# A change to a kernel

A Trainium2 kernel in Tile. Each change is traced through the code before it is run; then its result is given, and at the end why.

## The inputs

From the reference program:

~~~python
D_MODEL = 1024
BATCH = 1
SEQ = 512
DEPTH = 2
GRID_W = 64
CTX_LEN = 256
EPS = 1e-6
N_Q_HEADS = 8
N_KV_HEADS = 2
HEAD_DIM = 64
Q_PER_KV = N_Q_HEADS // N_KV_HEADS
ATTN_WIDTH = N_Q_HEADS * HEAD_DIM
KV_WIDTH = N_KV_HEADS * HEAD_DIM
Q_BLOCK = 128
ROPE_THETA = 10000.0
POOL_WINDOWS = (2, 4, 8, 16)
POOL_GROUP = 128
POOL_WIDTH = POOL_GROUP * len(POOL_WINDOWS)
SG_GROUPS = 4
SG_GROUP_WIDTH = 128
SG_CHUNK = 128
SG_WIDTH = SG_GROUPS * SG_GROUP_WIDTH
CONV_WIDTH = 512
CONV_K = 3
EVEN_IN = ATTN_WIDTH + 2 * KV_WIDTH + POOL_WIDTH
ODD_IN = 2 * SG_WIDTH + 3 * CONV_WIDTH
MIX_WIDTH = ATTN_WIDTH + POOL_WIDTH
N_GROUPS = 4
EXPERTS_PER_GROUP = 4
N_EXPERTS = N_GROUPS * EXPERTS_PER_GROUP
TOP_K = 2
D_EXPERT = 256
kernel_name = 'hybrid_diffusion_attn_pool_sgmlp_conv_hmoe'
~~~

The reference program's inputs, by name, type and shape:

~~~text
x: float32 [1, 512, 1024]
c: float32 [1, 1024]
ctx: float32 [1, 256, 1024]
c_ctx: float32 [1024]
mod_w: float32 [2, 1024, 6144]
mod_b: float32 [2, 6144]
norm1_g: float32 [2, 1024]
norm2_g: float32 [2, 1024]
even_w_in: float32 [1, 1024, 1280]
q_gain: float32 [1, 64]
k_gain: float32 [1, 64]
pool_w: float32 [1, 4, 128, 128]
pool_scale: float32 [1, 512]
even_w_out: float32 [1, 1024, 1024]
odd_w_in: float32 [1, 1024, 2560]
sg_gain: float32 [1, 4, 128]
sg_w: float32 [1, 4, 128, 128]
sg_b: float32 [1, 4, 128]
conv_w: float32 [1, 3, 1, 512]
odd_w_out: float32 [1, 1024, 1024]
router_g_w: float32 [2, 1024, 4]
router_g_b: float32 [2, 4]
router_e_w: float32 [2, 1024, 16]
router_e_b: float32 [2, 16]
w_gate: float32 [2, 16, 1024, 256]
w_up: float32 [2, 16, 1024, 256]
w_down: float32 [2, 16, 256, 1024]
~~~

## The kernel

This version passes the check below. Parts that the changes do not touch are left out, as marked.

~~~python
from contextlib import ExitStack
import numpy as np
import concourse.bass as bass
import concourse.bacc as bacc
import concourse.tile as tile
from concourse import mybir
from concourse.bass_utils import run_bass_kernel_spmd
F32 = mybir.dt.float32
F32R = mybir.dt.float32r
BF16 = mybir.dt.bfloat16
I32 = mybir.dt.int32
AF = mybir.ActivationFunctionType
# ... lines 13 to 15 left out
ENG = mybir.EngineType
D = 1024
SEQ = 512
CTX = 256
NT = SEQ // 128
KT = D // 128
# ... lines 22 to 25 left out
NE = 16
DE = 256
# ... lines 28 to 31 left out
HALF = D // 2
ORD = [4 * (u % 4) + u // 4 for u in range(NE)]
# ... lines 34 to 46 left out
def shape_constants():
# ... lines 48 to 58 left out
    rows = (pos // 64).astype(np.float32)[:, None] * inv
    cols = (pos % 64).astype(np.float32)[:, None] * inv
    rc = np.concatenate([np.cos(rows), np.cos(rows), np.cos(cols), np.cos(cols)], 1).astype(np.float32)
    rs = np.concatenate([-np.sin(rows), np.sin(rows), -np.sin(cols), np.sin(cols)], 1).astype(np.float32)
# ... lines 63 to 104 left out
def lay_out(i):
# ... lines 106 to 134 left out
    gu = np.stack([f["w_gate"], f["w_up"]], 3)
    gu = gu.reshape(2, NE, 2, 4, 128, 2, 2, DE // 2).transpose(0, 1, 2, 4, 3, 6, 5, 7)
    out["wgu"] = np.ascontiguousarray(gu).reshape(2 * NE * 2 * 128, 4 * 2 * DE)
# ... lines 138 to 141 left out
WE, WR, WS = (32, 20), (0, 0, 20), (12, 24)
# ... lines 143 to 151 left out
AH, G2, G3 = 3, 2, 4
PL = SEQ + 16
class Builder:
# ... lines 155 to 171 left out
    def pool(self, es, name, bufs=1, **kw):
        return es.enter_context(self.tc.tile_pool(name=name, bufs=bufs, reuse_waits="tile", **kw))
# ... lines 174 to 185 left out
    def layer(self, l):
        with ExitStack() as mx:
# ... lines 188 to 191 left out
            with es:
                self.raw2 = self.pool(es, f"raw2_{l}", bufs=RAW2, side="right")
                self.R = self.pool(es, f"rt{l}", side="right")
# ... lines 195 to 201 left out
    def fill(self, n=1):
        while n > 0 and self.fillers:
            try:
                next(self.fillers[0])
                n -= 1
            except StopIteration:
                self.fillers.pop(0)
# ... lines 209 to 217 left out
    def raw_any(self, src):
# ... lines 219 to 233 left out
        if GATE <= self.nraw <= RAW1 + RAW2 + RAW3 + 2:
            self.tc.add_manual_dep(self.last_load, self.gather[1].name,
# ... lines 236 to 238 left out
    def split(self, src):
# ... lines 240 to 242 left out
        self.last_hi = nc.scalar.copy(hi, src).ins
        nc.vector.tensor_tensor(lo, src, hi.bitcast(F32), op=ALU.subtract)
        return hi, lo
    def split_to(self, hi, lo, src):
        nc = self.nc
        nc.scalar.copy(hi, src)
# ... lines 249 to 282 left out
    def setup(self):
# ... lines 284 to 301 left out
        self.s1 = [k.tile([128, KT, 2], F32, name=f"s1_{l}") for l in range(2)]
        self.sh1 = [k.tile([128, KT, 2], F32, name=f"sh1_{l}") for l in range(2)]
        self.recI = k.tile([128, NT, 2], BF16, name="recI")
        for t in range(NT):
            nc.gpsimd.memset(self.recI[:, t, 0:1], 256.0 * t - OOB)
# ... lines 307 to 310 left out
        self.gather = {}
# ... lines 312 to 314 left out
    def table(self, func):
        t = self.sm.tile([128, 1], F32, name="tbl", bufs=1)
        self.nc.scalar.activation(t, self.ident[:, 0:1], func)
    def warm(self, n, after=None, sync=False, out=None):
        kind = mybir.DependencyClass.Sync if sync else mybir.DependencyClass.NoSync
        for _ in range(n):
            m = self.nc.tensor.matmul(self.ada if out is None else out, self.ones_b, self.ones_b[:, None, :].to_broadcast([128, 4, 128]),
                                      start=True, stop=True).ins
            if after is not None:
                self.tc.add_manual_dep(m, after.name, mybir.DependencyInfo(kind, mybir.DependencyReason.DATA),
                                       reason="clock")
                after = None
# ... lines 327 to 340 left out
    def front_end(self, l, fq):
# ... lines 342 to 344 left out
        nc.scalar.copy(row, self.ada[:, :256])
# ... lines 346 to 351 left out
        for m in range(M):
            nc.vector.tensor_tensor(self.s1[l][:, fs, m], cp[:, :, 1, m], col("bsc"), op=ALU.add)
            nc.vector.scalar_tensor_tensor(self.s1[l][:, fs, m], self.s1[l][:, fs, m], 1.0, col("n1"),
                                           op0=ALU.add, op1=ALU.mult)
            nc.vector.tensor_tensor(self.sh1[l][:, fs, m], cp[:, :, 0, m], col("bsh"), op=ALU.add)
    def ahead(self, loads, n=2):
# ... lines 358 to 363 left out
    def adaln_front(self, l):
        loads = [lambda n=n: self.raw(self.i["modw"][l, 0, n]) for n in range(8)]
        for n, w in self.ahead(loads):
# ... lines 367 to 370 left out
    def adaln_back(self, l):
# ... lines 372 to 374 left out
        for n, w in self.ahead(loads):
# ... lines 376 to 387 left out
    def router_parts(self, l, row, j0):
# ... lines 389 to 394 left out
        if j0 == 0:
            nc.vector.tensor_tensor(rw, rw, cp[:, :, :, None].to_broadcast([128, 2, 4, 20]), op=ALU.mult)
# ... lines 397 to 400 left out
        for kt in range(KT):
            nc.tensor.matmul(ps, col[:, kt // 4, kt % 4:kt % 4 + 1].to_broadcast([128, 128]), rw[:, kt // 4, kt % 4],
                             start=(kt == 0), stop=(kt == KT - 1))
        nc.vector.tensor_tensor(self.cb[l], ps, self.V("rb", 20 * l, 20 * l + 20), op=ALU.add)
    def adaln_back_dve(self, l):
        nc = self.nc
        scv = self.sc.rearrange("p (k m) -> p k m", m=2)
        steps = [(G, hf, kp) for G in (1, 2) for hf in range(2) for kp in range(4)]
        def load(G, hf, kp):
            src = self.i["modw"][l, G, 2 * kp:2 * kp + 2, :, hf * 1024:(hf + 1) * 1024]
            return self.raw(src.rearrange("k p n -> p k n")).rearrange("p (k n) -> p k n", k=2)
        def finish(G, hf, acc):
            for j in range(2):
                r = 32 * (2 * hf + j)
                nc.tensor.matmul(self.ada[r:r + 1], self.C("iota", 1, 2), acc[:, j * 512:(j + 1) * 512],
                                 start=True, stop=True, tile_position=(0, r))
            if hf == 0:
                nc.gpsimd.dma_start(self.modb.rearrange("(j r) n -> j r n", r=32)[:, 0], self.i["modb"][l, G - 1])
            if hf:
# ... lines 420 to 425 left out
        for n, w in self.ahead([lambda a=a: load(*a) for a in steps], AHD):
            G, hf, kp = steps[n]
            if kp == 0:
                acc = self.ad.tile([128, 1024], F32, name="acc", bufs=2)
            for k in range(2):
                s = scv[:, 2 * kp + k, 0:1]
                if kp == k == 0:
                    nc.scalar.activation(acc, w[:, k], AF.Copy, scale=s)
                else:
                    nc.vector.scalar_tensor_tensor(acc, w[:, k], s, acc, op0=ALU.mult, op1=ALU.add)
            if kp == 3:
                late.append((n + LAG, (G, hf, acc)))
            if late and late[0][0] <= n:
                finish(*late.pop(0)[1])
            yield
        for _ in range(LAG):
            yield
        while late:
            finish(*late.pop(0)[1])
# ... lines 445 to 455 left out
    def bcasts(self, eng=None):
        for nm in ("g1", "s2", "sh2"):
            self.bcast(nm, self.bcp, eng)
    def bcast(self, nm, pool, eng=None):
        t = pool.tile([128, D], F32, name="bc_" + nm)
        G, j = {"g1": (0, 0), "sh2": (0, 2), "s2": (1, 0)}[nm]
        src = self.rowd[self.l, G:G + 1, j:j + 2].rearrange("a j n -> a (j n)")
        (eng or self.nc.gpsimd).dma_start(t, src.to_broadcast([128, D]))
# ... lines 464 to 473 left out
    def normed(self, srcs, pool):
        ss = [self.row_ss(s, pool) for s in srcs]
        rs = [self.sm.tile([128, 1], F32, name="rstd", bufs=4) for _ in srcs]
# ... lines 477 to 479 left out
        for _ in range(4):
            link(next(steps[0]))
        for t in range(len(srcs)):
            for _ in range(4):
                link(next(steps[t]))
                if t + 1 < len(srcs):
                    link(next(steps[t + 1]))
# ... lines 487 to 490 left out
    def mod_T(self, xns, l, m, hi, lo, kt, ps, tmp, act=False, after=None):
# ... lines 492 to 495 left out
        s, b = self.s1[l][:, kt, m:m + 1], self.sh1[l][:, kt, m:m + 1]
        a = nc.scalar.activation(hi[:, kt, :], ps, AF.Identity, bias=b, scale=s).ins
# ... lines 498 to 500 left out
        if act:
            nc.scalar.activation(full, ps, AF.Identity, bias=b, scale=s)
# ... lines 503 to 518 left out
    def dense_tok(self, raws, aT, pp, toks=range(NT)):
# ... lines 520 to 529 left out
    def dense_feat(self, raws, aT, pp):
        outs = [pp.tile([128, 512], F32, name="acc", bufs=self.nacc) for _ in range(4)]
# ... lines 532 to 542 left out
    def rope_tables(self, T, n):
        a = T.tile([128, NT, HD], F32, name=f"ra_{n}")
        b = T.tile([128, NT, HD], F32, name=f"rb_{n}")
        for d, c, g in ((a, "rc", n + "g"), (b, "rs", n + "gs")):
            self.nc.gpsimd.tensor_tensor(d, self.C(c).rearrange("p (t d) -> p t d", t=NT),
                                         self.V(g)[:, None, :].to_broadcast([128, NT, HD]), op=ALU.mult)
        return a, b
    def even_mixer(self):
        nc, tc, i = self.nc, self.tc, self.i
        with ExitStack() as es:
# ... lines 553 to 558 left out
            with ExitStack() as e1:
# ... lines 560 to 565 left out
                qs = [pp.tile([128, 512], F32, name="acc", bufs=4) for _ in range(NT)]
                with ExitStack() as e2:
# ... lines 568 to 570 left out
                    with ExitStack() as e3:
# ... lines 572 to 580 left out
                        with tc.issue_after(self.last_sq):
                            nc.scalar.dma_start(self.cst, i["cst"][:, C_FIRST:])
                            self.table(AF.Exp)
                        nc.gpsimd.tensor_copy(self.tri_b, self.C("tri"))
                        nc.gpsimd.tensor_scalar(self.recI[:, :, 1], self.C("pcol").to_broadcast([128, NT]), 2.0, None, op0=ALU.mult)
# ... lines 586 to 598 left out
                        self.warm(WS[0], self.x_load[1], True, qs[3])
# ... lines 600 to 602 left out
                        self.warm(WS[1], None, True, qs[3])
                        for f in range(4):
# ... lines 605 to 611 left out
                            else:
                                rk = self.rope_kv(kv, NT, 2, kT, vst, pp, K)
                                next(rk)
                            for k4, h, l in self.chunk(wq[f // 2], f % 2, 4):
                                kt = 4 * (f // 2) + k4
# ... lines 617 to 619 left out
                    for t in range(NT):
                        nc.scalar.copy(qsb[:, t], qs[t])
# ... lines 622 to 625 left out
                    ps = [pp.tile([128, 512], F32, name="acc", bufs=4) for _ in range(4)]
                    def pproj(c, c2):
                        for k4, h, l in self.chunk(wp[c], c2, 4):
                            kt = 4 * c + k4
# ... lines 630 to 642 left out
                    for t in range(2):
                        r = self.row_rstd(cx[:, t], Q, "rp_s", 2)
                        nc.scalar.activation(cx[:, t], cx[:, t], AF.Copy, scale=r)
# ... lines 646 to 657 left out
                    next(rc)
                    rq = self.rope_q(qsb, qtab, qT, pp, Q)
                    next(rq)
                    pproj(1, 0)
                    self.fill(2)
                    next(rk, None)
                    rc.send((None, Q))
                    next(rc, None)
                    for _ in range(4):
                        next(rq)
                    pproj(1, 1)
                    self.fill(2)
                    for _ in rq:
                        pass
                    pT = []
                    for g in range(4):
# ... lines 674 to 677 left out
                        nc.scalar.copy(pt[:, o + 8:o + 8 + SEQ], ps[g])
# ... lines 679 to 683 left out
    def rms_rope(self, xn, nt, nh, tab, T):
        nc = self.nc
        bh = lambda v: v[:, :, None, :].to_broadcast([128, nt, nh, v.shape[-1]])
# ... lines 687 to 695 left out
    def rope_q(self, qsb, tab, qT, pp, T):
# ... lines 697 to 705 left out
        for t in range(NT):
            x = qsb[:, t].rearrange("p (o h d) -> p o h d", o=1, h=NH)
            nc.vector.tensor_tensor(x, x, r[:, None, t * NH:(t + 1) * NH, None].to_broadcast([128, 1, NH, HD]), op=ALU.mult)
# ... lines 709 to 715 left out
            for g in range(2):
# ... lines 717 to 720 left out
                nc.vector.tensor_copy(q, ps) if g else nc.scalar.copy(q, ps)
            yield
    def rope_kv(self, kv, nt, kc0, kT, vst, pp, K):
# ... lines 724 to 732 left out
        nc.vector.tensor_tensor(xn, k, r.rearrange("p (t h) -> p t h", h=2)[:, :, :, None].to_broadcast([128, nt, 2, HD]), op=ALU.mult)
        self.split_to(vst[:, kc0:kc0 + nt, :, 0:HD], vst[:, kc0:kc0 + nt, :, HD:], v)
        tab, T = yield
        if tab is None:
            nc.gpsimd.tensor_tensor(xn, xn, self.V("kg")[:, None, None, :].to_broadcast([128, nt, 2, HD]), op=ALU.mult)
# ... lines 738 to 742 left out
        for t0 in range(0, nt, 2):
            st = self.wsp.tile([128, 1024], F32R, name="wl").rearrange("p (t h q a d) -> p t h q a d", t=2, h=2, q=2, a=2)
            xt = x[:, t0:t0 + 2]
            for dd in range(2):
                nc.scalar.copy(st[:, :, :, 0, dd], xt)
                nc.vector.tensor_tensor(st[:, :, :, 1, dd], xt, st[:, :, :, 0, dd].bitcast(F32), op=ALU.subtract)
            for t in range(2):
# ... lines 750 to 754 left out
                nc.scalar.copy(kT[:, :, :, kc * 128:(kc + 1) * 128], ps)
    def attn(self, qT, kT, vst, pT):
        nc = self.nc
        with ExitStack() as e1:
            pp = self.opp = self.pool(self.mx, "at_ps", space=PSUM)
            S = self.pool(e1, "at_s", bufs=2)
            st = {}
            def scores(h, t):
                sp = pp.tile([128, 1024], F32, name="sp", bufs=2)
                kv = h // 4
                for a, b in ((0, 512), (512, NKEY)):
                    for p in range(2):
                        nc.tensor.matmul(sp[:, a:b], qT[:, h, t * 128:(t + 1) * 128], kT[:, kv, p, a:b],
                                         start=(p == 0), stop=(p == 1))
                mx = self.sm.tile([128, 1], F32, name="mx", bufs=4)
                st["last"] = nc.vector.tensor_reduce(mx, sp[:, :NKEY], axis=AX.X, op=ALU.max).ins
                nb = self.sm.tile([128, 1], F32, name="nb", bufs=4)
                nc.vector.tensor_scalar(nb, mx, -0.125, None, op0=ALU.mult)
                pe = S.tile([128, NKEY], F32, name="pe")
                if t % 2 == 0:
                    st["sm", h, t // 2] = self.sm.tile([128, 2], F32, name="psum", bufs=4)
                nc.scalar.activation(pe, sp[:, :NKEY], AF.Exp, bias=nb, scale=0.125,
                                     accum_out=st["sm", h, t // 2][:, t % 2:t % 2 + 1])
                st["pe", h, t] = pe
            def transp(h, t):
                pe = st.pop(("pe", h, t))
                if t % 2 == 0:
                    st["p", h, t // 2] = tuple(S.tile([128, NKC, 256], F32R, name=n) for n in ("ph", "pl"))
# ... lines 783 to 791 left out
            def values(h, tt):
                kv = h // 4
                ph, pl = st.pop(("p", h, tt))
# ... lines 795 to 798 left out
                os = S.tile([128, 256], F32, name="os")
                nc.scalar.copy(os, po[:, :256])
                ri = self.sm.tile([128, 2], F32, name="ri", bufs=4)
                nc.vector.reciprocal(ri, st.pop(("sm", h, tt)))
# ... lines 803 to 805 left out
                if h % 2 == 0:
                    st["otm"] = S.tile([128, 2, 2, HD], F32, name="otm")
                otm = st["otm"]
                nc.vector.tensor_tensor(otm[:, :, h % 2], ov, ri[:, :, None].to_broadcast([128, 2, HD]), op=ALU.mult)
# ... lines 810 to 817 left out
            for j in range(n + 3):
# ... lines 819 to 831 left out
                if j in (19, 22, 25, 28):
                    self.pooling((j - 19) // 3, pT, poolw, pp, st["last"])
        self.fill_all()
    def pooling(self, g, pT, poolw, pp, after):
# ... lines 836 to 845 left out
        with self.tc.issue_after(after):
# ... lines 847 to 858 left out
        nc.scalar.activation(self.mixpool[:, 0, g], ps, AF.Copy, scale=s)
        nc.vector.scalar_tensor_tensor(self.mixpool[:, 1, g], ps, s, self.mixpool[:, 0, g].bitcast(F32),
                                       op0=ALU.mult, op1=ALU.subtract)
    def odd_mixer(self):
        nc, tc, i = self.nc, self.tc, self.i
        with ExitStack() as e1:
# ... lines 865 to 876 left out
            if WE[0]:
                self.warm(WE[0])
                self.warm(WE[1], self.h_load, True)
# ... lines 880 to 886 left out
            with tc.issue_after(self.last_sq):
                self.table(AF.Exp)
            sgw = T.tile([128, 512], F32, name="sgw")
            sgbt = T.tile([128, 512], F32, name="sgb")
            with tc.issue_after(self.last_sq):
# ... lines 892 to 902 left out
            for t in range(NT):
                v = T.tile([128, 4, 128], F32, name="vn", bufs=NT)
                nc.vector.tensor_tensor(v, vs[t].rearrange("p (g c) -> p g c", g=4),
                                        r[:, 4 * t:4 * t + 4, None].to_broadcast([128, 4, 128]), op=ALU.mult)
# ... lines 907 to 910 left out
            for g in range(4):
# ... lines 912 to 914 left out
                nc.vector.scalar_tensor_tensor(sT[:, g].rearrange("p (n c) -> p n c", n=4), ps, self.V("sgg", g, g + 1),
                                               sgb[:, g, None, :].to_broadcast([128, 4, 128]), op0=ALU.mult, op1=ALU.add)
# ... lines 917 to 919 left out
            for g in range(4):
                nc.scalar.copy(z[:, g, 1:1 + SEQ], hs[g])
# ... lines 922 to 926 left out
            for g in range(4):
                zc = T.tile([128, SEQ], F32, name="zc", bufs=2)
                nc.scalar.activation(zc, z[:, g, 0:SEQ], AF.Copy, scale=cw[:, 0, g:g + 1])
# ... lines 930 to 940 left out
    def op_acc(self):
        t = self.opp.tile([128, 1024], F32, name="sp", bufs=2)
        return [t[:, 0:512], t[:, 512:1024]]
    def op_load(self, wname, half):
        ws = {c: self.raw(self.i[wname][half, c]) for c in (1, 0)}
        return [lambda c=c, c2=c2: [(4 * c + k, h, lo) for k, h, lo in self.chunk(ws[c], c2, 4)] for c, c2 in self.ORDER]
# ... lines 947 to 956 left out
    def out_proj(self, wname, l):
        nc, tc = self.nc, self.tc
        R = self.R
        self.td = self.dr.tile([2 * SEQ, HALF], F32, name=f"td{l}")
        self.acc = self.out.rearrange("s (h d) -> (s h) d", h=2) if l == 1 else self.dr.tile([2 * SEQ, HALF], F32, name="hd")
# ... lines 962 to 966 left out
        g2 = self.bc["g2"] = R.tile([128, HALF], F32, name="bc_g2")
        for j in range(2):
            (nc.scalar if G2Q else nc.gpsimd).dma_start(g2[64 * j:64 * j + 64], self.rowd[l, 1, 2 + j:3 + j].to_broadcast([64, HALF]))
# ... lines 970 to 973 left out
        with ExitStack() as es:
            S = self.pool(es, f"op{l}")
# ... lines 976 to 980 left out
            def logits(src, half, dst):
                ps = pp.tile([128, 512], F32, name="tp", bufs=2).rearrange("p (k n) -> p k n", k=4)
                for k4 in range(4):
                    nc.tensor.transpose(ps[:, k4], src[:, k4 * 128:(k4 + 1) * 128], self.ident)
                tT = S.tile([128, 4, 128], F32, name="tT", bufs=2)
                nc.scalar.copy(tT, ps)
                def products():
                    for k4 in range(4):
                        kt = 4 * half + k4
                        m = nc.tensor.matmul(dst, tT[:, k4], rw[:, kt], start=False, stop=(kt == KT - 1),
# ... lines 991 to 993 left out
            def scaled(t, half):
                cs = slice(half * 512, (half + 1) * 512)
                if not half:
                    us[t] = S.tile([128, D], F32, name="u", bufs=3)
                return nc.vector.tensor_tensor(us[t][:, cs], self.h[:, t, cs], self.bc["s2"][:, cs], op=ALU.mult).ins
            def update(y, t, half):
                cs = slice(half * 512, (half + 1) * 512)
                z = S.tile([128, 512], F32, name="yo", bufs=2)
                nc.vector.tensor_tensor(z, y, self.bc["g1"][:, cs], op=ALU.mult)
                (nc.gpsimd if half == 0 else nc.vector).tensor_tensor(self.h[:, t, cs], self.h[:, t, cs], z, op=ALU.add)
                last = scaled(t, half) if half or t < 2 else None
                junk = S.tile([128, 512], BF16, name="junk")
                nc.scalar.activation(junk, self.h[:, t, cs], AF.Square, accum_out=ssq[:, half, t:t + 1])
                if half:
                    nc.scalar.dma_start(accv[t], self.h[:, t])
                return last
# ... lines 1010 to 1024 left out
            def store(t, r, cut=0, q=None):
# ... lines 1026 to 1028 left out
                if cut < D:
                    nc.scalar.activation(u[:, cut:], u[:, cut:], AF.Copy, scale=r)
# ... lines 1031 to 1038 left out
            for t in range(2):
                update(y0[t], t, 0)
            ya = self.op_acc()
            for n in range(4):
                chs.append(w1[n]())
                proj(ya, chs[n], (0, 1), 4, 3)
                if n < 2:
                    update(y0[2 + n], 2 + n, 0)
                if parts:
                    parts.pop(0)()
                parts.append(tr(n, 0))
            for t in (0, 1):
                update(ya[t], t, 1)
            yb = [None, None] + self.op_acc()
            late = []
            for n in (3, 2, 1, 0):
# ... lines 1055 to 1059 left out
                if n == 3:
                    parts.pop(0)()
                    parts += [tr(0, 1), tr(1, 1)]
                    ra = rstd(0)
                if n == 2:
                    parts.pop(0)()
                    parts.pop(0)()
# ... lines 1067 to 1071 left out
            for t in (2, 3):
                for ch in late:
                    proj(yb, ch, (t,), 2, 5)
                if t == 2:
                    last = update(yb[t], t, 1)
                else:
                    with tc.issue_after(last):
                        update(yb[t], t, 1)
                m = tr(t, 1)()
                rb[t], last_rs = rstd1(t)
                if t == 2:
                    with tc.issue_after(last):
                        scaled(3, 0)
                store(t, rb[t], CUT[t - 2], nc.scalar if t - 2 in SQ else None)
            self.warm(WR[0], m)
            with tc.issue_after(last_rs):
                for t in (2, 3):
                    lgs(t, rb[t])
    def moe(self, l):
        nc = self.nc
        with ExitStack() as es:
            R = self.R = self.pool(es, f"mt{l}")
            self.raw3 = self.pool(es, f"raw3_{l}", bufs=RAW3) if RAW3 else None
            self.nraw = 0
            self.gbuf = [R.tile([128, 2, HALF], F32, name=f"gath{j}") for j in range(GB)]
# ... lines 1097 to 1104 stand in the diff
                accv = self.acc.rearrange("(t p h) d -> t p (h d)", p=128, h=2)
                for t in range(NT):
                    ld = nc.sync.dma_start(self.h[:, t], accv[t]).ins
                    self.behind_adds(ld)
                    if not t:
                        self.h_load = ld
    def route(self, R, pp):
        nc = self.nc
        v = nc.vector
        T3 = lambda nm: R.tile([128, NT, 4], F32, name=nm)
        T2 = lambda nm: R.tile([128, NT], F32, name=nm)
        T4 = lambda nm, dt=F32: R.tile([128, NT, 4, 4], dt, name=nm)
        f = lambda z: z.rearrange("p t g e -> p t (g e)")
# ... lines 1118 to 1124 stand in the diff
            n = 4 - d
            last = 5 * (n - 1) + 1
            v.tensor_tensor(bt[:, :, d:d + last:5], e[:, :, d:4], e[:, :, 0:n], op=ALU.is_gt)
            v.tensor_tensor(bt[:, :, 4 * d:4 * d + last:5], e[:, :, 0:n], e[:, :, d:4], op=ALU.is_ge)
        rk = R.tile([128, NT, 5, 4], F32, name="rk")
        v.tensor_reduce(rk.rearrange("p t g e -> p (t g) e"), bt.rearrange("p a (i j) -> p a i j", j=4), axis=AX.X, op=ALU.add)
        ohg = T3("ohg")
        v.tensor_scalar(ohg, rk[:, :, 0], 0.0, None, op0=ALU.is_equal)
        re = rk[:, :, 1:5]
        gb = ohg[:, :, :, None].to_broadcast([128, NT, 4, 4])
        Ab, E1, E2 = T4("Ab", BF16), T4("E1"), T4("E2")
        v.scalar_tensor_tensor(Ab, re, 1.5, gb, op0=ALU.is_lt, op1=ALU.mult)
        A = f(Ab)
        pos = pp.tile([128, 512], F32, name="hp")[:, :(NT + 1) * NE].rearrange("p (t e) -> p t e", e=NE)
        for t in range(NT + 1):
            for s in range(t):
# ... lines 1141 to 1143 left out
        pa = R.tile([128, NT, NE], F32, name="pa")
        v.tensor_tensor(pa, pos[:, 0:NT], A, op=ALU.mult)
        cnt = R.tile([128, NE], F32, name="cnt")
        v.tensor_copy(cnt, pos[:, NT])
        self.warm(WR[1], m.ins)
        yield pa, rec, cnt
# ... lines 1150 to 1159 left out
        v.tensor_tensor(eg, g, gmx[:, :, None].to_broadcast([128, NT, 4]), op=ALU.subtract)
# ... lines 1161 to 1176 left out
        v.tensor_copy(rec[:, :, :, 2], tE(f(Wt)))
        v.tensor_tensor(wr, tE(f(Wt)), rec[:, :, :, 2], op=ALU.subtract)
        v.tensor_copy(rec[:, :, :, 3], wr)
        v.tensor_tensor(wq, wr, rec[:, :, :, 3], op=ALU.subtract)
        v.tensor_copy(rec[:, :, :, 4], wq)
        yield
    def route_extra(self, R, tb):
        nc, v = self.nc, self.nc.vector
        cnt = tb["cnt"]
# ... lines 1186 to 1188 left out
        for th in (256.0, 384.0):
            v.tensor_scalar(tmp, cnt, th, None, op0=ALU.is_gt)
# ... lines 1191 to 1200 left out
        xid = self.C("xid")[:, :, None].to_broadcast([128, NX, NE])
        v.tensor_tensor(selx, cb[:, None, 0:NE].to_broadcast([128, NX, NE]), xid, op=ALU.is_le)
        v.tensor_tensor(selt, cb[:, None, 1:NE + 1].to_broadcast([128, NX, NE]), xid, op=ALU.is_gt)
        v.tensor_tensor(selx, selx, selt, op=ALU.mult)
        off = R.tile([128, NX, NE], F32, name="off")
        v.tensor_tensor(off, xid, cb[:, None, 0:NE].to_broadcast([128, NX, NE]), op=ALU.subtract)
        v.tensor_scalar(off, off, -128.0, -128.0, op0=ALU.mult, op1=ALU.add)
        xe = R.tile([128, NX], F32, name="xe")
        v.tensor_tensor(selt, selx, self.C("iota", 0, NE)[:, None, :].to_broadcast([128, NX, NE]), op=ALU.mult)
# ... lines 1210 to 1212 left out
        tb.update(selx=selx, off=off, xe=xe, nx=nx)
    def onehot(self, pos, b, pool):
        oh = pool.tile([128, NT, 2, 64], BF16, name="oh", bufs=4)
        io = self.C("iota", 1 + 64 * b, 65 + 64 * b)
        self.nc.vector.tensor_tensor(oh, io[:, None, None, :].to_broadcast([128, NT, 2, 64]),
                                     pos[:, :, None, None].to_broadcast([128, NT, 2, 64]), op=ALU.is_equal)
        return oh.rearrange("p t h s -> p t (h s)")
    def slots(self, oh, rec, ps, ids=True):
        n = ps.shape[-1]
        if ids:
            self.nc.tensor.matmul(ps, self.tri_b, self.oob[:, :n], start=True, stop=False)
        for t in range(NT):
            m = self.nc.tensor.matmul(ps, oh[:, t], rec[:, t], start=(t == 0 and not ids), stop=(t == NT - 1))
        return m.ins
    def decode_idx(self, ps, n, R, tag):
        idx = R.tile([128, n], I32, name="idx" + tag)
        with self.nc.allow_low_precision(reason="integers"):
            return idx, self.nc.vector.tensor_reduce(idx, ps[:, :, 0:2], axis=AX.X, op=ALU.add).ins
    def decode_w(self, ps, n, R, tag):
        w = R.tile([128, n], F32, name="w" + tag)
        self.nc.vector.tensor_reduce(w, ps, axis=AX.X, op=ALU.add)
        return w
    def experts(self, l, es):
        nc, tc = self.nc, self.tc
        R = self.R
        S = self.pool(es, f"mo{l}", bufs=2)
        pp = self.pool(es, f"mop{l}", space=PSUM)
        rt = self.route(R, pp)
        pa, rec, cnt = next(rt)
# ... lines 1242 to 1285 stand in the diff
            le = l * NE + ORD[u]
            ws = [self.raw_any(gui[(le * 2 + c) * 128:(le * 2 + c + 1) * 128]) for c in range(2)]
            ws.append(self.raw_any(dni[le * 128:(le + 1) * 128]))
            return ws
        def counts():
            c = R.tile([1, NE], I32, name="cnti")
            nc.vector.tensor_copy(c.rearrange("p (a b) -> p a b", a=4), cnt[0:1].rearrange("p (b a) -> p a b", a=4))
            regs = []
            for u in range(0, NE, 4):
                _, r = nc.values_load_multi_w_load_instructions(
                    c[0:1, u:u + 4], engines=[ENG.PE, ENG.Activation, ENG.DVE], min_val=0, max_val=SEQ,
                    skip_runtime_bounds_check_because="numbers of tokens")
                regs += r
            return regs
# ... lines 1300 to 1365 stand in the diff
    def rows(self, u, k, idx):
        self.gather[u] = self.nc.gpsimd.indirect_dma_start(out=self.gbuf[u % len(self.gbuf)][:, k], out_offset=None,
                                                           in_=self.td,
                                                           in_offset=bass.IndirectOffsetOnAxis(ap=idx, axis=0),
                                                           bounds_check=2 * SEQ - 1, oob_is_err=False).ins
    def unit_t(self, u, k, S, pp):
        nc = self.nc
        g = self.gbuf[u % len(self.gbuf)]
        tp = pp.tile([128, 4, 128], F32, name="tp", bufs=2)
        for c in range(4):
            nc.tensor.transpose(tp[:, c], g[:, k, c * 128:(c + 1) * 128], self.ident)
        tf = S.tile([128, 4, 128], F32, name="tf", bufs=3)
        nc.scalar.copy(tf[:, 0:2], tp[:, 0:2])
        nc.vector.tensor_copy(tf[:, 2:4], tp[:, 2:4])
# ... lines 1380 to 1398 stand in the diff
        nc.scalar.copy(hf, hp)
        return hf
    def down(self, hf, u, k, w, ws, pp):
        nc = self.nc
        yp = pp.tile([128, HALF], F32, name="yp", bufs=2)
        for j in range(2):
            for c in range(2):
                nc.tensor.matmul(yp[64 * c:64 * c + 64], hf[:, 64 * j:64 * j + 64],
                                 ws[2][:, j * 1024 + c * 512:j * 1024 + c * 512 + 512],
                                 start=(j == 0), stop=(j == 1), tile_position=(0, 64 * c), skip_group_check=True)
        nc.vector.scalar_tensor_tensor(self.ys[u % len(self.ys)][:, k], yp, w, self.bc["g2"], op0=ALU.mult, op1=ALU.mult)
    def add_rows(self, u, k, idx, after=None):
        tc = self.tc
        s = self.nc.gpsimd.indirect_dma_start(out=self.acc, out_offset=bass.IndirectOffsetOnAxis(ap=idx, axis=0),
                                              in_=self.ys[u % len(self.ys)][:, k], in_offset=None,
                                              bounds_check=2 * SEQ - 1, oob_is_err=False, compute_op=ALU.add).ins
        if after is not None:
            tc.add_manual_dep(s, after.name, mybir.DependencyInfo(mybir.DependencyClass.NoSync, mybir.DependencyReason.DATA),
                              reason="gathers first")
        if u < NE:
            g = u % 4
            for (v, kk), o in self.added.items():
                if v == u or v % 4 != g:
                    tc.declare_no_dep(s, o.name, reason="other rows")
                else:
                    self.wait_for(s, o)
        else:
            self.behind_adds(s)
        self.added[u, k] = s
    def wait_for(self, ins, before):
        self.tc.add_manual_dep(ins, before.name,
                               mybir.DependencyInfo(mybir.DependencyClass.Sync, mybir.DependencyReason.DATA),
                               reason="the same rows")
# ... lines 1432 to 1434 left out
    def extra_tables(self, l, x, tb, S, pp, tag):
        nc, v = self.nc, self.nc.vector
        R = self.R
        px = R.tile([128, NT, NE], F32, name="px")
        v.tensor_tensor(px, tb["pa"], tb["off"][:, x, None, :].to_broadcast([128, NT, NE]), op=ALU.add)
        v.tensor_tensor(px, px, tb["selx"][:, x, None, :].to_broadcast([128, NT, NE]), op=ALU.mult)
        pos = R.tile([128, NT], F32, name="posx")
        v.tensor_reduce(pos, px, axis=AX.X, op=ALU.add)
        rx = R.tile([128, NT, 3, NE], F32, name="rx")
        v.tensor_tensor(rx, tb["rec"][:, :, :, 2:5].rearrange("p e t c -> p t c e"),
                        tb["selx"][:, x, None, None, :].to_broadcast([128, NT, 3, NE]), op=ALU.mult)
        rr = R.tile([128, NT, 3], F32, name="rr")
        v.tensor_reduce(rr, rx, axis=AX.X, op=ALU.add)
        rb = R.tile([128, NT, 5], BF16, name="rrb")
        v.tensor_copy(rb[:, :, 2:5], rr)
        v.tensor_copy(rb[:, :, 0:2], self.recI)
        sp = pp.tile([128, 512], F32, name="hp")[:, :10].rearrange("p (e c) -> p e c", c=5)
        for k in range(2):
            self.slots(self.onehot(pos, k, S), rb, sp[:, k])
        idx, _ = self.decode_idx(sp, 2, R, "x" + tag)
        w = self.decode_w(sp[:, :, 2:5], 2, R, "x" + tag)
        wi = R.tile([128, 3], F32, name="wif")
        pc = self.C("pcol")
        for c in range(3):
            m, o = (256.0, l * NE * 256 + c * 128) if c < 2 else (128.0, l * NE * 128)
            v.scalar_tensor_tensor(wi[:, c:c + 1], tb["xe"][:, x:x + 1], m, pc, op0=ALU.mult, op1=ALU.add)
            v.tensor_scalar(wi[:, c:c + 1], wi[:, c:c + 1], float(o), None, op0=ALU.add)
        wii = R.tile([128, 3], I32, name="wii" + tag)
        v.tensor_copy(wii, wi)
        def load():
            ws = []
            for c in range(3):
                t = self.raw2.tile([128, 2048], F32, name="raw")
                src = self.i["wgu"] if c < 2 else self.i["wdn"]
                nc.gpsimd.indirect_dma_start(out=t, out_offset=None, in_=src,
                                             in_offset=bass.IndirectOffsetOnAxis(ap=wii[:, c:c + 1], axis=0),
                                             bounds_check=src.shape[0] - 1, oob_is_err=False)
                ws.append(t)
            return ws
        return [idx[:, k:k + 1] for k in range(2)], [w[:, k:k + 1] for k in range(2)], load
    def extras(self, l, tb, S, pp, x0):
        nc, tc = self.nc, self.tc
        _, regs = nc.values_load_multi_w_load_instructions(
            tb["nx"][0:1, 0:1], engines=list(mybir.ALL_ENGINES), min_val=0, max_val=NX,
            skip_runtime_bounds_check_because="the number of further blocks")
        with ExitStack() as es:
            for x in range(x0, NX):
                es.enter_context(tc.If(regs[0] > x))
                ids, w, load = self.extra_tables(l, x, tb, S, pp, "d")
                ws = load()
                for k in range(2):
                    self.rows(NE + x, k, ids[k])
                    gu = self.gu_new(pp)
# ... lines 1488 to 1494 stand in the diff
def kernel(**inputs):
    arrays = lay_out(inputs)
    nc = bacc.Bacc("TRN2", target_bir_lowering=False, num_devices=1)
    ins = {n: nc.dram_tensor(n, arrays[n].shape, mybir.dt.from_np(arrays[n].dtype), kind="ExternalInput").ap()
           for n in NAMES}
    out = nc.dram_tensor("out", (SEQ, D), F32, kind="ExternalOutput").ap()
    with tile.TileContext(nc) as tc:
        Builder(tc, ins, out).build()
    r = run_bass_kernel_spmd(nc, [{n: arrays[n] for n in NAMES}], core_ids=[0])
    return r.results[0]["out"].reshape(1, SEQ, D)
~~~

## The check

Each version is built for the chip and then run in the instruction-level simulator with its race detector on. The run must end, and the outputs must be finite and agree with the reference within bounds. A version can fail by a data race, a semaphore race, a deadlock, NaN or inf, wrong values, a read of memory that it has not written, or a refusal by the build. The simulator fills memory that was never written with NaN and refuses most reads of bytes that still belong to an earlier tile. Tile gives a tile its slot at its first write; tiles of one tag take their slots in the order in which the code first writes them, while other ready work may be reordered; a deadlock over slots is found when the kernel is built.

## Change 1, to the kernel above

~~~diff
--- before.py
+++ after.py
@@ -1097,8 +1097,6 @@
             for g in self.gbuf:
                 nc.scalar.activation(g.rearrange("p b d -> p (b d)"), self.h[:, 0], AF.Copy, scale=0.0)
             self.ys = [R.tile([128, 2, HALF], F32, name=f"ys{j}") for j in range(YS)]
-            for y in self.ys:
-                nc.gpsimd.memset(y, 0.0)
             self.added = {}
             self.experts(l, es)
             if l == 0:
@@ -1118,7 +1116,7 @@
         bE = lambda ap: ap[:, :, None].to_broadcast([128, NT, NE])
         tE = lambda z: z.rearrange("p t e -> p e t")
         rec = R.tile([128, NE, NT, 5], BF16, name="rec")
-        nc.gpsimd.tensor_copy(rec[:, :, :, 0:2], self.recI[:, None].to_broadcast([128, NE, NT, 2]))
+        nc.scalar.copy(rec[:, :, :, 0:2], self.recI[:, None].to_broadcast([128, NE, NT, 2]))
         bt = self.bt
         e = self.lg.rearrange("p t (g e) -> p (t g) e", e=4)
         for d in range(1, 4):
@@ -1242,44 +1240,46 @@
         tb = dict(pa=pa, rec=rec, cnt=cnt)
         gui, dni = self.i["wgu"], self.i["wdn"]
         ids, ws_, th, ws, gu, nrows = {}, {}, {}, {}, {}, {}
-        def table(n):
-            return pp.tile([128, 512], F32, name="hp")[:, :n * 10].rearrange("p (e c) -> p e c", c=5)
-        def group(a, b):
-            sp = table(b - a)
-            for u in range(a, b):
-                for k in range(2):
-                    self.slots(self.onehot(pa[:, :, ORD[u]], k, S), rec[:, ORD[u]], sp[:, 2 * (u - a) + k])
-            n = 2 * (b - a)
-            idx, _ = self.decode_idx(sp, n, R, str(a))
-            w = self.decode_w(sp[:, :, 2:5], n, R, str(a))
-            for u in range(a, b):
-                for k in range(2):
-                    j = 2 * (u - a) + k
-                    ids[u, k], ws_[u, k] = idx[:, j:j + 1], w[:, j:j + 1]
+        def table():
+            return pp.tile([128, 512], F32, name="hp")[:, :20].rearrange("p (e c) -> p e c", c=5)
+        pairs = [(u, k) for u in range(2) for k in range(2)]
+        ohs = {}
+        def onehots(a):
+            for u, k in pairs:
+                ohs[a + u, k] = self.onehot(pa[:, :, ORD[a + u]], k, S)
+        def group(a):
+            sp = table()
+            for u, k in pairs:
+                self.slots(ohs.pop((a + u, k)), rec[:, ORD[a + u]], sp[:, 2 * u + k])
+            idx, _ = self.decode_idx(sp, 4, R, str(a))
+            w = self.decode_w(sp[:, :, 2:5], 4, R, str(a))
+            for u, k in pairs:
+                j = 2 * u + k
+                ids[a + u, k], ws_[a + u, k] = idx[:, j:j + 1], w[:, j:j + 1]
         def first_group():
-            sp = table(2)
-            ohs = {}
-            for k in range(2):
-                for u in range(2):
+            sp = table()
+            order = [(0, 0), (1, 0), (0, 1), (1, 1)]
+            for n in range(5):
+                if n < 4:
+                    u, k = order[n]
+                    ohs[u, k] = self.onehot(pa[:, :, ORD[u]], k, S)
+                if n:
+                    u, k = order[n - 1]
                     j = 2 * u + k
-                    ohs[u, k] = oh = self.onehot(pa[:, :, ORD[u]], k, S)
-                    m = self.slots(oh, rec[:, ORD[u], :, 0:2], sp[:, j, 0:2])
+                    m = self.slots(ohs[u, k], rec[:, ORD[u], :, 0:2], sp[:, j, 0:2])
                     ids[u, k], last = self.decode_idx(sp[:, j:j + 1], 1, R, f"f{j}")
                     self.rows(u, k, ids[u, k])
-                    if k == 0 and u:
-                        self.warm(WR[2], m)
-                        th.update({(n, 0): self.unit_t(n, 0, S, pp) for n in range(2)})
-            with tc.issue_after(last):
-                next(rt)
+            self.warm(WR[2], m)
+            next(rt)
             for u in range(2):
-                for k in range(2):
-                    j = 2 * u + k
-                    self.slots(ohs[u, k], rec[:, ORD[u], :, 2:5], sp[:, j, 2:5], False)
+                th[u, 0] = self.unit_t(u, 0, S, pp)
+            return sp, last
+        def first_weights(sp):
+            for u, k in pairs:
+                self.slots(ohs.pop((u, k)), rec[:, ORD[u], :, 2:5], sp[:, 2 * u + k, 2:5], False)
             w = self.decode_w(sp[:, :, 2:5], 4, R, "f")
-            for u in range(2):
-                for k in range(2):
-                    ws_[u, k] = w[:, 2 * u + k:2 * u + k + 1]
-            return last
+            for u, k in pairs:
+                ws_[u, k] = w[:, 2 * u + k:2 * u + k + 1]
         def load(u):
             if u >= NE:
                 return xload[u - NE]()
@@ -1300,66 +1300,74 @@
         nst = STRAIGHT[l]
         n = NE + nst
         xload = {}
-        last = first_group()
-        ahead = 2
-        ws[0] = load(0)
-        with tc.issue_after(last):
+        with tc.manual_schedule(engines={ENG.PE, ENG.Activation, ENG.DVE}):
+            sp, last = first_group()
+            ahead = 2
+            ws[0] = load(0)
             gu[0] = self.gu_new(pp)
-            self.gu_half(gu[0], th[0, 0], ws[0], 0)
-            self.gu_half(gu[0], th.pop((0, 0)), ws[0], 1)
-        for u in range(n):
-            if u + 1 < n:
-                ws[u + 1] = load(u + 1)
-            if u == 0:
-                with tc.issue_after(last):
-                    regs = counts()
-                group(2, 6)
-            if u == G2:
-                group(6, 10)
-            if u == G3:
-                group(10, 16)
-            if u == 5:
-                with tc.issue_after(last):
+            for c in range(2):
+                self.gu_half(gu[0], th[0, 0], ws[0], c)
+            th.pop((0, 0))
+            first_weights(sp)
+            for y in self.ys:
+                nc.scalar.activation(y[:, 1], self.h[:, 0, :HALF], AF.Copy, scale=0.0)
+            onehots(2)
+            regs = counts()
+            for u in range(n):
+                if u + 1 < n:
+                    ws[u + 1] = load(u + 1)
+                sg = self.gated(gu[u], S)
+                if u % 2 == 0 and u + 2 < NE:
+                    group(u + 2)
+                if u == 6:
+                    for x in range(nst):
+                        (ids[NE + x, 0], ids[NE + x, 1]), (ws_[NE + x, 0], ws_[NE + x, 1]), xload[x] = self.extra_tables(l, x, tb, S, pp, str(x))
+                while ahead < min(n, u + AH + 1) and (ahead, 0) in ids:
+                    for k in range(2):
+                        self.rows(ahead, k, ids[ahead, k])
+                    ahead += 1
+                if u + 2 < n:
+                    th[u + 2, 0] = self.unit_t(u + 2, 0, S, pp)
+                more = u + 1 < n
+                if more:
+                    gu[u + 1] = self.gu_new(pp)
+                    self.gu_half(gu[u + 1], th[u + 1, 0], ws[u + 1], 0, 0, 2)
+                hf = self.hidden(sg, S, pp)
+                if more:
+                    self.gu_half(gu[u + 1], th[u + 1, 0], ws[u + 1], 0, 2, 4)
+                gu.pop(u)
+                def one():
+                    self.down(hf, u, 0, ws_[u, 0], ws[u], pp)
+                def rest(a, b):
+                    if more:
+                        self.gu_half(gu[u + 1], th[u + 1, 0], ws[u + 1], 1, a, b)
+                def both():
+                    t1 = self.unit_t(u, 1, S, pp)
+                    one()
+                    g1 = self.gu_new(pp)
+                    for c in range(2):
+                        self.gu_half(g1, t1, ws[u], c)
+                    s1 = self.gated(g1, S)
+                    rest(0, 2)
+                    h1 = self.hidden(s1, S, pp)
+                    rest(2, 4)
+                    self.down(h1, u, 1, ws_[u, 1], ws[u], pp)
+                if u < NE:
+                    with tc.If(regs[u] > 64) as cmp:
+                        both()
+                    with cmp.Else():
+                        one()
+                        rest(0, 4)
+                else:
+                    both()
+                th.pop((u + 1, 0), None)
+                ws.pop(u)
+                for k in range(2):
+                    self.add_rows(u, k, ids[u, k], self.gather[ahead - 1])
+                if u % 2 == 0 and u + 4 < NE:
+                    onehots(u + 4)
+                if u == 4:
                     self.route_extra(R, tb)
-            if u == 6:
-                for x in range(nst):
-                    (ids[NE + x, 0], ids[NE + x, 1]), (ws_[NE + x, 0], ws_[NE + x, 1]), xload[x] = self.extra_tables(l, x, tb, S, pp, str(x))
-            while ahead < min(n, u + AH + 1):
-                for k in range(2):
-                    self.rows(ahead, k, ids[ahead, k])
-                ahead += 1
-            if u + 2 < n:
-                th[u + 2, 0] = self.unit_t(u + 2, 0, S, pp)
-            if u + 1 < n:
-                gu[u + 1] = self.gu_new(pp)
-                self.gu_half(gu[u + 1], th[u + 1, 0], ws[u + 1], 0)
-            hf = self.hidden(gu.pop(u), S, pp)
-            def rest():
-                if u + 1 < n:
-                    self.gu_half(gu[u + 1], th[u + 1, 0], ws[u + 1], 1)
-            def one():
-                self.down(hf, u, 0, ws_[u, 0], ws[u], pp)
-            def both():
-                t1 = self.unit_t(u, 1, S, pp)
-                one()
-                g1 = self.gu_new(pp)
-                self.gu_half(g1, t1, ws[u], 0)
-                self.gu_half(g1, t1, ws[u], 1)
-                rest()
-                h1 = self.hidden(g1, S, pp)
-                self.down(h1, u, 1, ws_[u, 1], ws[u], pp)
-            if u < NE:
-                with tc.If(regs[u] > 64) as cmp:
-                    both()
-                with cmp.Else():
-                    one()
-                    rest()
-            else:
-                both()
-            th.pop((u + 1, 0), None)
-            ws.pop(u)
-            for k in range(2):
-                self.add_rows(u, k, ids[u, k], self.gather[ahead - 1])
         if l == 0:
             self.pre = [self.raws("wodd", g) for g in (1, 2)]
         self.extras(l, tb, S, pp, nst)
@@ -1380,19 +1388,22 @@
         return tf
     def gu_new(self, pp):
         return pp.tile([128, DE], F32, name="gu", bufs=2)
-    def gu_half(self, gu, tf, ws, c):
-        for k4 in range(4):
+    def gu_half(self, gu, tf, ws, c, a=0, b=4):
+        for k4 in range(a, b):
             for j in range(2):
                 self.nc.tensor.matmul(gu[64 * j:64 * j + 64], tf[:, k4, 64 * c:64 * c + 64],
                                       ws[c][:, k4 * 512 + j * 256:k4 * 512 + j * 256 + 256],
                                       start=(c == k4 == 0), stop=(c == 1 and k4 == 3), tile_position=(0, 64 * j),
                                       skip_group_check=True)
-    def hidden(self, gu, S, pp):
+    def gated(self, gu, S):
         nc = self.nc
         sg = S.tile([128, 128], F32, name="sg")
         nc.scalar.activation(sg, gu[:, 0:128], AF.Silu)
         hm = S.tile([128, 128], F32, name="hm")
         nc.vector.tensor_tensor(hm, gu[:, 128:256], sg, op=ALU.mult)
+        return hm
+    def hidden(self, hm, S, pp):
+        nc = self.nc
         hp = pp.tile([128, 512], F32, name="hp")[:, :128]
         nc.tensor.transpose(hp, hm, self.ident)
         hf = S.tile([128, 128], F32, name="hf")
@@ -1488,7 +1499,7 @@
                     tf = self.unit_t(NE + x, k, S, pp)
                     for c in range(2):
                         self.gu_half(gu, tf, ws, c)
-                    self.down(self.hidden(gu, S, pp), NE + x, k, w[k], ws, pp)
+                    self.down(self.hidden(self.gated(gu, S), S, pp), NE + x, k, w[k], ws, pp)
                     self.add_rows(NE + x, k, ids[k])
 NAMES = ["x", "ctx", "cst", "vec", "modw", "modb", "n2", "wq", "wkv", "wp", "woe", "wodd", "woo",
          "poolw", "sgw", "sgb", "rw", "wgu", "wdn"]
~~~

### Trace

**1. Hunks in order.**
- `moe`: drops the GpSimd memset of all of `ys`.
- `route`: the copy `recI` → `rec[..., 0:2]` (bf16, SBUF) moves from GpSimd to ScalarE.
- `experts`, helpers: `group(a)` covers two experts in 20 columns of PSUM tag `hp`. One-hots (tag `oh`, bufs=4) are built earlier by `onehots` and kept in `ohs`. `first_group` is reordered and `first_weights` is split off.
- `experts`, loop: wrapped in `manual_schedule` for PE, ACT, DVE. ScalarE zeroes `y[:, 1]`. `route_extra` moves to the end of u=4. The `rows` loop gains `(ahead, 0) in ids`.
- `gu_half` gains a k4 range; `hidden` splits into `gated` (SBUF tags `sg`, `hm`, bufs=2 from pool `S`) and `hidden` (tags `hp`, `hf`).
- `extras`: call adapted to the split.

**2. Removed memset of `ys`.** Is half 0 read unwritten? `add_rows(u, 0)` reads `ys[u % YS][:, 0]`. `one()` writes all 128 × 512 of it through `down(hf, u, 0, ...)`, in `both()` and in the `Else`. Half 1 is written by `down` only in `both()`. The activation with `scale=0.0` covers it before the loop, reading `self.h[:, 0, :HALF]`, shape [128, 512] like `y[:, 1]`. Its `h` values are the finite ones that `out_proj` stores, so 0 × h is 0. In `extras`, `down(..., k)` precedes `add_rows(..., k)`. Both halves have a writer.

**3. ScalarE copy into `rec`.** Values are `256t − OOB` and `2·pcol`, already bf16, so passing through fp32 returns them unchanged. Source is SBUF with a step-0 dimension; the output has three free dimensions, starts at offset 0 and is bf16 in SBUF. Both `recI` columns are written in `setup` and `even_mixer`. Legal and defined.

**4. `oh` slots.** `first_group` takes all four slots: (0,0), (1,0), (0,1), (1,1). Their last readers are the `first_weights` matmuls. Can `onehots(2)` on DVE wait for something behind it? Those matmuls need `rec[..., 2:5]`, written by `next(rt)` earlier on DVE, and on PE they follow `gu_half` and `unit_t`, whose DVE copies are also earlier. No cycle.
- u=0: `group(2)` pops four, `onehots(4)` refills.
- u=2: `group(4)`, `onehots(6)`.
- u=10: `group(12)`, `onehots(14)`.
- u=12: `group(14)`; 16 < 16 is false, no refill.
- u=6: `group(8)` empties the tag before `extra_tables` calls `onehot`, each consumed at once; `onehots(10)` follows.

At most four tiles are live, and each is read before its replacement is written.

**5. `hp` slot.** With no `bufs` given it has one bank: tp 2 + gu 2 + yp 2 + hp 1 = 7 of 8. Code order is `pos`, first `sp`, `group` table, `extra_tables` table, `hidden`. The first `sp` lives until `decode_w` in `first_weights`; between lie only `unit_t` (tp), `gu_half` (gu) and `warm`. The readers of `pos` printed are `pa` and `cnt`, before the first yield. Whether the left-out second part of `route` reads `pos` is not visible; the first `sp` was allocated before `next(rt)` before the change too. Each later `hp` tile is drained by a DVE or ACT instruction that precedes the next allocation.

**6. Written-bits in the first `sp`.** The Trainium skill, "PSUM — Partial Sum Buffer", states that a start matmul clears the bits of the whole bank on its quadrants but leaves data, and warns against two groups open in one bank. Groups j = 0, 2, 1, 3 each open with `start=True` and run t = 0..3 before the next `slots` call; program order on PE is fixed, and that page says matmuls complete in order. `first_weights` groups start at `t == 0` with `ids=False`, in columns 2:5, likewise sequential. `warm` writes `self.ada`, another tile. No group is interrupted.

**7. Split accumulation into `gu[u+1]`.** Order: c=0 k4 0–1, the `hidden` transpose, c=0 k4 2–3, then c=1 inside the branch. `start=(c == k4 == 0)` fires once per j, and j=0 and j=1 use partitions 0–63 and 64–127, different quadrants. The intervening starts go to hp, tp, yp and `g1`, each its own PSUM tile and bank. All eight (c, k4) pairs are issued in either branch: `rest(0,2)` plus `rest(2,4)`, or `rest(0,4)`. The sum is complete before `gated(gu[u+1])` on the next trip.

**8. `gu`, `hm`, `hf`, `tf` slots.**
- gu: `gated(gu[u])` ends gu[u] at the top of the trip; gu[u+1] takes the other slot and `g1` the freed one. `gated(g1)` frees it for gu[u+2].
- hm: one for `sg`, consumed by `hidden` before the If; one for `s1` inside. Two slots suffice.
- hf: `hf` is read by `one()`; `h1`'s takes the second slot.
- tf (3): at u=0, th[0] is finished by the pre-loop `gu_half`; th[1], th[2] and `t1` make three. At u=5, th[6], th[7], `t1`. th[u+1] is last read in `rest`, before trip u+1 allocates th[u+3].

**9. `rows` and `ids`.** AH = 3.
- u=0: `group(2)` gives ids 2, 3; ahead goes 2→4.
- u=1: limit 5, (4,0) absent, ahead stays; `unit_t(3)` has its rows.
- u=2: `group(4)`, limit 6, rows 4, 5, then `unit_t(4)`.
- u=12: rows 14, 15.
- u=13: limit min(n, 17), rows 16 if nst > 0; ids exist from u=6, after `route_extra` at the end of u=4.

Every `unit_t(u+2)` follows its gather, and `self.gather[ahead - 1]` exists. Can a gather overwrite a live `gbuf`? The limit `u + AH + 1` is unchanged and the new condition only delays gathers. The reach is u+3 against `unit_t(u, 1)`, and `first_group` touches buffers 0 and 1 only. `GB` is defined in left-out lines. The `NoSync` edge points at a gather already earlier in code.

**10. Removed `issue_after(last)` blocks.** They added ordering edges only; data waits come from tile accesses. `counts()` reads `cnt`, written before the first yield. `add_rows` and its waits between accumulating DMAs are untouched.

**11. `manual_schedule`.** The Trainium skill does not say what it does, nor how it treats `tc.If` inside it. Taken as code order on three engines, steps 4 to 8 show the slots of `oh`, `hp`, `gu`, `hm`, `hf` and `tf` released by an instruction earlier in code, so in-order queues cannot block in a ring over them. GpSimd and SP stay free. Weight slot counts `RAW*` are left out; the position of `load(u + 1)` in the trip is the same. SBUF change is small: `idx`/`w` tiles are per group, 16 bytes each.

**12. Weighing.** No printed line leads to a fault. The riskiest new access is `add_rows` reading `ys` without the full memset; `one()` in both branches and the `y[:, 1]` activation close it. Next is the held `oh` set, closed by `ohs.pop` in `group` ahead of each `onehots`. The remaining risk is in the builder: a refusal or slot deadlock under the fixed order, or a complaint about half 0 being written only inside branches. The version is expected to pass.

Verdict before the run: it passes the check (chance of passing: 69 in 100).

### Result

The version passed the check. It also gave the right result on a Trainium2 chip.

## Why change 1 passed

A near version read memory that it had not written, or went out of bounds:

~~~text
RuntimeError: Attempt to read data for sbuf tensor ys2_3139 (id: 470) accessed memory that's potentially conflicting with
  - mixpool_1257 (line 199, 
~~~

From that version to this one:

~~~diff
--- before.py
+++ after.py
@@ -1310,4 +1310,6 @@
             th.pop((0, 0))
             first_weights(sp)
+            for y in self.ys:
+                nc.scalar.activation(y[:, 1], self.h[:, 0, :HALF], AF.Copy, scale=0.0)
             onehots(2)
             regs = counts()
~~~

The weakest place is the scatter source `self.ys[u % len(self.ys)][:, k]`, once the memset of `ys` is gone. The loop issues `add_rows(u, k, ...)` for both k, outside the `tc.If(regs[u] > 64)`. Half 0 is written by `one()` in either branch. Half 1 is written by `down(h1, u, 1, ...)` only in `both()`, so an expert with at most 64 tokens leaves it untouched while the DMA still names it as source.

The rule comes from the message and the check: the simulator refuses most reads of bytes that still belong to an earlier tile. The line `nc.scalar.activation(y[:, 1], self.h[:, 0, :HALF], AF.Copy, scale=0.0)` meets it by writing half 1 of every `ys` tile before the loop. In the kernel before the change, `nc.gpsimd.memset(y, 0.0)` did this.

The near version lacks those two lines. Its message names a read of `ys2_3139` over bytes of `mixpool_1257`. As printed it does not name the instruction. In the printed code only `add_rows` reads `ys`, and half 0 always has a writer, so the reader is `add_rows` with k = 1 after an `Else` branch, before any `both()` wrote that half.

On a chip that fault is likely harmless: empty slots appear to decode to out-of-range indices, which `bounds_check` with `oob_is_err=False` would drop (not run).

The trace in hindsight. The forecast was right. Step 2 decided it: it found half 1 written "only in `both()`" and the activation covering it, the line the near version lacks.

Step 11's "16 bytes each" holds, per partition, for `group`'s [128, 4] tiles, the ones that the change resizes. Step 12 is false in "`ohs.pop` in `group` ahead of each `onehots`": `onehots(2)` comes before any `group`, and its slots are freed by the last readers, the matmuls in `first_weights`, as step 4 says. It had no effect.

Steps 5 (second part of `route`, bank total without `ada`), 9 (`GB`) and 11 (`RAW*`) rested on left-out lines; step 11 guessed that `manual_schedule` means code order. The pass settles step 12's doubts: no refusal, no slot deadlock, no complaint about half 0. The chip run gave the right result.

To carry over. When a memset of a buffer is removed or narrowed, list every part that a DMA outside a `tc.If` names as source, and check that each part has a writer on both branches or before the loop, even where the indices are meant to discard those rows.
